# A change to a kernel

A Trainium2 kernel in raw Bass. Each change is traced through the code before it is run; then its result is given, and at the end why.

## The inputs

From the reference program:

~~~python
D_MODEL = 1024
BATCH = 1
SEQ = 1024
DEPTH = 1
N_BRANCH = 4
BW = 256
EPS = 1e-6
RWKV_HEADS = 4
RWKV_HEAD = BW // RWKV_HEADS
RWKV_DECAY_LORA = 64
RWKV_A_LORA = 64
RWKV_SHIFT_WIDTH = 3 * BW + RWKV_DECAY_LORA + RWKV_A_LORA
RWKV_LN_EPS = 64e-5
HGRN_HEADS = 4
HGRN_EXPAND = BW // HGRN_HEADS
HGRN_VHEAD = BW // HGRN_HEADS
HGRN_CHUNK = 64
RET_HEADS = 4
RET_VHEAD = BW // RET_HEADS
RET_QKHEAD = RET_VHEAD // 2
RET_QK = RET_HEADS * RET_QKHEAD
RET_CHUNK = 128
ROPE_BASE = 10000.0
LRU_BLOCKS = 4
LRU_BLOCK = BW // LRU_BLOCKS
CONV_WIDTH = 4
LRU_C = 8.0
IN_SPLITS = (
    BW, BW, BW, RWKV_DECAY_LORA, RWKV_A_LORA, BW,
    BW, BW, BW, BW,
    RET_QK, RET_QK, BW, BW,
    BW, BW,
    N_BRANCH * D_MODEL,
)
IN_WIDTH = sum(IN_SPLITS)
kernel_name = "hybrid_rwkv7_hgrn2_retnet_rglru_trunk"
~~~

The reference program's inputs, by name, type and shape:

~~~text
x: float32 [1, 1024, 1024]
c: float32 [1, 1024]
norm_g: float32 [1, 1024]
w_mod: float32 [1, 1024, 3072]
b_mod: float32 [1, 3072]
w_in: float32 [1, 1024, 7552]
rwkv_mu: float32 [1, 896]
rwkv_w0: float32 [1, 256]
rwkv_w2: float32 [1, 64, 256]
rwkv_a0: float32 [1, 256]
rwkv_a2: float32 [1, 64, 256]
rwkv_kk: float32 [1, 256]
rwkv_ka: float32 [1, 256]
rwkv_rk: float32 [1, 256]
rwkv_ln_g: float32 [1, 256]
rwkv_ln_b: float32 [1, 256]
hgrn_lb: float32 [1, 256]
hgrn_norm_g: float32 [1, 256]
ret_norm_g: float32 [1, 256]
lru_conv_w: float32 [1, 4, 256]
lru_conv_b: float32 [1, 256]
lru_wa: float32 [1, 4, 64, 64]
lru_ba: float32 [1, 256]
lru_wx: float32 [1, 4, 64, 64]
lru_bx: float32 [1, 256]
lru_lam: float32 [1, 256]
w_branch: float32 [1, 4, 256, 1024]
w_out: float32 [1, 1024, 1024]
final_g: float32 [1024]
~~~

## The kernel

This version passes the check below. Parts that the changes do not touch are left out, as marked.

~~~python
from contextlib import ExitStack
import numpy as np
import concourse.bass as bass
from concourse import mybir
F32 = mybir.dt.float32
F32R = mybir.dt.float32r
ACT = mybir.ActivationFunctionType
ALU = mybir.AluOpType
P = 128
T = 1024
D = 1024
BW = 256
KT = D // P
HALF = 512
NT = T // P
# ... lines 16 to 22 left out
BQ, BF, BI, BG = 9, 11, 13, 15
CQ, CK, CV, CG = 17, 18, 19, 21
DX, DG = 23, 25
MG = 27
# ... lines 27 to 43 left out
BULK_D = [DX, DX + 1, DG, DG + 1]
BULK_A = [AR, AR + 1, AK, AK + 1, AV, AV + 1, AWA]
BULK_C = [CQ, CK, CV, CV + 1, CG, CG + 1]
# ... lines 47 to 49 left out
MERGE_TILES = [(b, m) for b in MERGE_BRANCHES for m in range(D // P)]
BULK = (BULK_D + BULK_A + BULK_C + [MG + 8 * b + m for b, m in MERGE_TILES[:16]] + BULK_B1 + BULK_B2
        + [MG + 8 * b + m for b, m in MERGE_TILES[16:]])
BULK_AT = {ct: n for n, ct in enumerate(BULK)}
Y_SLOT = {3: 2, 2: 6, 0: 2, 1: 10}
MERGED = 16
def build(nc, ins, out_d):
    x_d, w_mod_d, w_in_d, w_branch_d, w_out_d = (ins[n] for n in ("x", "w_mod", "w_in", "w_branch", "w_out"))
    with ExitStack() as ctx:
        def sb(name, shape, dt=F32):
            return ctx.enter_context(nc.sbuf_tensor(name, shape, dt))
        def sem(name):
            return ctx.enter_context(nc.semaphore(name))
        counts = {}
        def after(s):
            counts[s.name] = counts.get(s.name, 0) + 1
            return counts[s.name]
        s_params_landed = sem("params_landed")
        s_x_landed = [sem(f"x_landed{i}") for i in range(8)]
# ... lines 69 to 71 left out
        s_w_landed = [sem(f"w_landed{i}") for i in range(2)]
# ... lines 73 to 84 stand in the diff
        s_xn_ready = sem("xn_ready")
# ... lines 86 to 88 left out
        s_mod_read = sem("mod_read")
# ... lines 90 to 94 left out
        s_squares = sem("squares")
        s_head_sums = sem("head_sums")
        s_roots = sem("roots")
# ... lines 98 to 149 left out
        s_cond_ready = sem("cond_ready")
# ... lines 151 to 157 stand in the diff
        s_lb_exp = sem("lb_exp")
# ... lines 159 to 161 left out
        s_lru_q_ready = sem("lru_q_ready")
# ... lines 163 to 173 stand in the diff
        s_lb_ready = sem("lb_ready")
# ... lines 175 to 186 left out
        s_h_rms = sem("h_rms")
# ... lines 188 to 193 stand in the diff
        w_hi = [sb(f"w_hi{i}", [P, 4, P], F32R) for i in range(2)]
# ... lines 195 to 204 left out
        def slot(i):
            return slots[:, i, :]
        def pair(i):
            return slots[:, i:i + 2, :]
        def pc(name, j=0):
            a = PCOL[name][0] + j
            return par[:, a:a + 1]
# ... lines 212 to 220 left out
        cond, ssq, rs, gs, sh = (small[:, a:a + 8] for a in (0, 8, 16, 24, 32))
        sp8, omlb, lball = small[:, 40:42], small[:, 42:44], small[:, 44:46]
        sc1, sc2, sc3, sc4 = (small[:, a:a + 2] for a in (46, 48, 50, 52))
# ... lines 224 to 228 left out
        hn_f32 = [st(HALF * i, HALF) for i in range(4)]
        scratch = st(2048, T)
# ... lines 231 to 237 left out
        Ep = st(0, 260).rearrange("p (g t) -> p g t", t=65)
# ... lines 239 to 269 left out
        block = ctx.enter_context(nc.Block())
# ... lines 271 to 283 stand in the diff
                    if bi >= 1:
                        sp.wait_ge(s_w_lo_ready, 2 * bi + p - 1)
                    src = w_in_d[0, p * 512:(p + 1) * 512, ct * P:(ct + 1) * P]
                    sp.dma_start(w_raw[p][:, :, :], src.rearrange("(k p) c -> p k c", p=P)).then_inc(
                        s_w_landed[p], 16)
                if ct >= MG:
                    b, m = MERGE_TILES[merge]
                    if merge >= 2:
                        sp.wait_ge(s_br_done, 2 * (merge - 1))
                    src = w_branch_d[0, b, :, m * P:(m + 1) * P]
                    sp.dma_start(w_branch[merge % 2][:, :, :], src.rearrange("(k p) c -> p k c", p=P)).then_inc(
                        s_w_branch_landed[merge % 2], 16)
                    merge += 1
        @block.gpsimd
# ... lines 298 to 303 stand in the diff
                        if p == 0:
                            pool.wait_ge(s_w_first_used, bi)
                        else:
                            pool.wait_ge(s_proj_done, 2 * bi)
                    nc.gpsimd.tensor_copy(w_hi[p][:, :, :], w_raw[p][:, :, :]).then_inc(s_w_hi_ready, 1)
                    pool.wait_ge(s_w_hi_ready, after(s_w_hi_ready))
                    nc.gpsimd.tensor_tensor(w_lo[p][:, :, :], w_raw[p][:, :, :],
                                            w_hi[p][:, :, :].bitcast(F32), ALU.subtract).then_inc(s_w_lo_ready, 1)
# ... lines 312 to 318 stand in the diff
                    ct = BULK[bi]
                    banks = (0, 1) if bi % 2 == 0 else (2, 3)
                    if state["after_merge"]:
                        pe.wait_ge(s_merged, 2 * state["merge"])
                        pe.wait_ge(s_evac, 2 * bi)
                        state["after_merge"] = False
# ... lines 325 to 339 stand in the diff
                                t0 = (4 * n + i4) * P
                                for k4 in range(4):
                                    k = 4 * p + k4
                                    for q, (h, w) in enumerate(((hn_hi, w_hi), (hn_lo, w_hi), (hn_hi, w_lo))):
                                        last = mm(o, h[:, k, t0:t0 + P], w[p][:, k4, :],
                                                  start=(p == 0 and i4 == 0 and k4 == 0 and q == 0),
# ... lines 346 to 377 stand in the diff
                if mi:
                    pe.wait_ge(s_merged, 2 * mi - 1 + n)
                for k in range(2):
                    last = mm(bank[2 + n][:, :], w_branch[mi % 2][:, k, :], slot(y + k)[:, n * HALF:(n + 1) * HALF],
                              start=(k == 0), stop=(k == 1))
                last.then_inc(s_br_done, 1)
                if n == 1:
                    state["merge"] += 1
                    state["after_merge"] = True
            pe.wait_ge(s_tables_landed, TAB_DMAS)
            for u in range(16):
# ... lines 389 to 394 stand in the diff
                    last = pe.transpose(bank[4 + u % 4][:, i4 * P:(i4 + 1) * P],
                                        slot(MERGED + 4 * n + i4)[:, k * P:(k + 1) * P], ident)
                last.then_inc(s_xn_turned, 1)
                if u == 3:
                    pe.wait_ge(s_mod_acc, 8)
                    pe.wait_ge(s_ones_ready, 1)
# ... lines 401 to 408 stand in the diff
                for g in range(2):
                    for n in range(2):
                        q = 4 + 2 * g + n
                        pe.wait_ge(s_hn_f32_ready, 16)
                        if j:
# ... lines 414 to 420 stand in the diff
                    for n in range(2):
# ... lines 422 to 424 left out
                            pe.wait_ge(s_gates_ready, 8 + 2 * g + n + 1)
# ... lines 426 to 432 stand in the diff
                    for n in range(2):
                        mm(bank[4 + 2 * j + n][:, :], blockones,
# ... lines 435 to 447 stand in the diff
                    i = 4 * n + i4
# ... lines 449 to 459 left out
            for i in range(NT):
# ... lines 461 to 474 left out
                                  skip_group_check=True)
# ... lines 476 to 482 stand in the diff
            def rwkv_products(i):
                ts = slice(i * P, (i + 1) * P)
# ... lines 485 to 495 left out
                turn(bank[5][:, 384:512], k_end[:, 2:4, :]).then_inc(s_a_tm2_done, 1)
                for par in range(2):
                    r = slice(64 * par, 64 * par + 64)
                    for a, src in enumerate((b_hat, k_hat)):
                        for j in range(2):
                            for c in range(2):
# ... lines 502 to 508 stand in the diff
                    for j in range(2):
# ... lines 510 to 513 left out
            def each(f):
                for h in range(4):
                    for c in range(2):
                        last = f(h, slice(64 * c, 64 * c + 64), c)
                return last
            def rwkv_inverse(i):
# ... lines 520 to 542 stand in the diff
# ... lines 543 to 553 left out
                for h in range(4):
                    r = slice(64 * (h % 2), 64 * (h % 2) + 64)
# ... lines 556 to 562 stand in the diff
                    hc = slice(h * C, (h + 1) * C)
# ... lines 564 to 567 left out
                for h in range(4):
                    r = slice(64 * (h % 2), 64 * (h % 2) + 64)
                    hc = slice(h * C, (h + 1) * C)
                    o = bank[5][r, (h // 2) * C:(h // 2 + 1) * C]
                    mm(o, tm2[rc, hc], u_sb[rc, hc], start=True, stop=False, skip_group_check=True)
# ... lines 573 to 579 stand in the diff
# ... lines 580 to 599 left out
            for i in range(NT):
# ... lines 601 to 608 left out
                for hh in range(2):
                    r = slice(64 * hh, 64 * hh + 64)
                    for j in range(2):
# ... lines 612 to 617 left out
                        for l in range(NLOW):
                            for nb in range(4):
# ... lines 620 to 622 left out
                                else:
                                    cs = slice(i * P + 32 * nb, i * P + 32 * nb + 32)
                                    lhs, rhs = slot(12 + j)[r, cs], slot(0 + j)[r, cs]
                                c0 = j * 192 + l * 32
# ... lines 627 to 634 stand in the diff
                    j, r = h // 2, slice(64 * (h % 2), 64 * (h % 2) + 64)
                    hc = slice(64 * h, 64 * h + 64)
# ... lines 637 to 643 left out
                for h in range(4):
                    j, r = h // 2, slice(64 * (h % 2), 64 * (h % 2) + 64)
# ... lines 646 to 658 stand in the diff
            for n in range(2):
                mm(bank[4 + n][:, :], st(2048, P), slot(3)[:, n * HALF:(n + 1) * HALF], start=True, stop=True).then_inc(s_gate_done, 1)
# ... lines 661 to 674 left out
        def _(act):
# ... lines 676 to 680 left out
            for g, name in enumerate(("lru_wa", "lru_wx")):
                for q in range(4):
                    j, r = q // 2, slice(64 * (q % 2), 64 * (q % 2) + 64)
                    act.dma_start(lru_w[r, 2 * g + j, r], ins[name][0, q, :, :]).then_inc(s_lru_w_landed, 16)
# ... lines 685 to 703 stand in the diff
                act.wait_ge(s_hn_hi_ready, after(s_hn_hi_ready))
            act.wait_ge(s_lam_abs, 1)
            nc.scalar.activation(sc2, sc1, ACT.Exp, scale=-1.0).then_inc(s_lam_exp, 1)
# ... lines 707 to 710 left out
            state = {"bi": 0, "merge": 0}
            def evac(count):
                for _ in range(count):
                    bi = state["bi"]
                    ct = BULK[bi]
                    banks = (0, 1) if bi % 2 == 0 else (2, 3)
                    for n in range(2):
                        act.wait_ge(s_proj_done, 2 * bi + n + 1)
                        src = bank[banks[n]][:, :]
                        if ct in TIME_MAJOR:
                            s0, j = TIME_MAJOR[ct]
                            dst = pair(s0).rearrange("p a t -> p (a t)").rearrange("p (i c) -> p i c", i=NT)
                            nc.scalar.activation(dst[:, 4 * n:4 * n + 4, j * P:(j + 1) * P],
                                                 src.rearrange("p (i c) -> p i c", c=P), ACT.Copy).then_inc(s_evac, 1)
                            act.wait_ge(s_evac, after(s_evac))
                        else:
                            nc.scalar.activation(slot(PROJ[ct])[:, halves(n)], src,
                                                 ACT.Silu if ct in GATED else ACT.Copy).then_inc(s_evac, 1)
                            act.wait_ge(s_evac, after(s_evac))
                    state["bi"] += 1
            def merge_gate():
                bi, mi = state["bi"], state["merge"]
                for n in range(2):
                    act.wait_ge(s_proj_done, 2 * bi + n + 1)
                    if mi:
                        act.wait_ge(s_merged, 2 * (mi - 1) + n + 1)
                    nc.scalar.activation(sig[n], bank[n][:, :], ACT.Sigmoid).then_inc(s_evac, 1)
                    act.wait_ge(s_evac, after(s_evac))
                state["bi"] += 1
                state["merge"] += 1
            act.wait_ge(s_mod_read, 2)
            evac(4)
            for j in range(2):
                for g, bias in enumerate(("ba", "bx")):
                    for n in range(2):
                        act.wait_ge(s_gates_done, 4 * j + 2 * g + n + 1)
                        dst = slot(j) if g == 0 else slot(14 + j)
                        nc.scalar.activation(dst[:, halves(n)], bank[4 + 2 * g + n][:, :], ACT.Sigmoid,
                                             bias=pc(bias, j)).then_inc(s_gates_ready, 1)
# ... lines 750 to 756 left out
            for j in range(2):
                act.wait_ge(s_lru_q_ready, j + 1)
                nc.scalar.activation(slot(6 + j), slot(6 + j), ACT.Sqrt, scale=2.0).then_inc(s_lru_mult, 1)
                act.wait_ge(s_lru_mult, after(s_lru_mult))
            evac(7)
# ... lines 762 to 767 stand in the diff
                    for n in range(2):
                        act.wait_ge(s_gates_done, 8 + 4 * j + 2 * g + n + 1)
                        dst = slot(j) if g == 0 else slot(14 + j)
                        nc.scalar.activation(dst[:, halves(n)], bank[4 + 2 * g + n][:, :], ACT.Sigmoid,
                                             bias=pc(bias, j)).then_inc(s_gates_ready, 1)
                        act.wait_ge(s_gates_ready, after(s_gates_ready))
            for j in range(2):
# ... lines 775 to 781 stand in the diff
                    nc.scalar.activation(slot(18 + j)[:, halves(n)], bank[4 + 2 * j + n][:, :], ACT.Sqrt)\
                        .then_inc(s_roots, 1)
# ... lines 784 to 792 stand in the diff
                                     bank[4 + n][:, :].rearrange("p (i c) -> p i c", c=P), ACT.Copy)\
                    .then_inc(s_kz_tm_ready, 1)
                act.wait_ge(s_kz_tm_ready, after(s_kz_tm_ready))
            for i in range(NT):
                act.wait_ge(s_ret_o_done, i + 1)
                nc.scalar.activation(pair(18)[:, :, i * P:(i + 1) * P],
                                     bank[7][:, 0:256].rearrange("p (j t) -> p j t", j=2), ACT.Copy)\
                    .then_inc(s_ret_o_ready, 1)
# ... lines 801 to 825 stand in the diff
                if i:
                    act.wait_ge(s_a_y_done, 4 * i)
# ... lines 828 to 833 stand in the diff
                act.wait_ge(s_a_tm2_done, i + 1)
                nc.scalar.activation(tm2, bank[5][:, :], ACT.Copy).then_inc(s_a_tm_ready, 1)
# ... lines 836 to 838 left out
                nc.scalar.activation(p_sb, bank[4][:, 0:256], ACT.Copy).then_inc(s_a_p_ready, 1)
# ... lines 840 to 846 left out
# ... lines 847 to 862 stand in the diff
            for j in range(2):
                nc.scalar.activation(slot(12 + j), slot(4 + j), ACT.Sigmoid, scale=-1.0).then_inc(s_b_k_sig, 1)
# ... lines 865 to 867 left out
            for j in range(2):
                act.wait_ge(s_b_f_ready, j + 1)
# ... lines 870 to 879 stand in the diff
# ... lines 880 to 885 left out
                if i + 1 < NT:
# ... lines 887 to 904 stand in the diff
                act.dma_start(slot(XR[i]), x_d[0, i * P:(i + 1) * P, :]).then_inc(s_xr_landed[i], 16)
            for tt in range(NT):
# ... lines 907 to 922 left out
        def _(dve):
# ... lines 924 to 932 left out
            nc.vector.tensor_tensor(sc1, lam, sc3, MAX).then_inc(s_lam_abs, 1)
            dve.wait_ge(s_lam_abs, after(s_lam_abs))
            lb = pcs("lb")
# ... lines 936 to 942 stand in the diff
# ... lines 943 to 952 left out
            nc.vector.tensor_tensor(sh, bank[0][:, 0:8], b_mod[:, 0:8], ADD).then_inc(s_mod_read, 1)
            dve.wait_ge(s_mod_read, after(s_mod_read))
            nc.vector.scalar_tensor_tensor(out=gs, in0=bank[0][:, 8:16], scalar=1.0, in1=b_mod[:, 8:16],
                                           op0=ADD, op1=ADD).then_inc(s_mod_read, 1)
            dve.wait_ge(s_mod_read, after(s_mod_read))
            nc.vector.tensor_tensor(gs, gs, pcs("norm_g"), MUL).then_inc(s_vector_step, 1)
# ... lines 959 to 977 stand in the diff
            nc.vector.reciprocal(sc1, sc1).then_inc(s_vector_step, 1)
            dve.wait_ge(s_vector_step, after(s_vector_step))
            nc.vector.tensor_tensor(sc1, sc1, sc2, MUL).then_inc(s_vector_step, 1)
            dve.wait_ge(s_vector_step, after(s_vector_step))
            nc.vector.tensor_tensor(sc2, sc1, sc1, MUL).then_inc(s_vector_step, 1)
# ... lines 983 to 1141 left out
            def normed(o, tmp, turn, gain, g, final):
                for j in range(2):
                    dve.wait_ge(s_roots, 4 * turn + 2 * j + 2)
                    nc.vector.reciprocal(slot(tmp + j), slot(tmp + j)).then_inc(s_vector_step, 1)
                    dve.wait_ge(s_vector_step, after(s_vector_step))
                    nc.vector.tensor_tensor(slot(o + j), slot(o + j), slot(tmp + j), MUL).then_inc(s_vector_step, 1)
                    dve.wait_ge(s_vector_step, after(s_vector_step))
# ... lines 1149 to 1160 stand in the diff
                b, m = MERGE_TILES[mi]
                bi = BULK_AT[MG + 8 * b + m]
                for n in range(2):
                    dve.wait_ge(s_evac, 2 * bi + n + 1)
                    dve.wait_ge(s_br_done, 2 * mi + n + 1)
                    o = slot(MERGED + m)[:, halves(n)]
                    if mi < 8:
                        nc.vector.tensor_tensor(o, sig[n], bank[2 + n][:, :], MUL).then_inc(s_merged, 1)
                        dve.wait_ge(s_merged, after(s_merged))
                    else:
                        nc.vector.tensor_tensor(sig[n], sig[n], bank[2 + n][:, :], MUL).then_inc(s_vector_step, 1)
                        dve.wait_ge(s_vector_step, after(s_vector_step))
                        nc.vector.tensor_tensor(o, o, sig[n], ADD).then_inc(s_merged, 1)
                        dve.wait_ge(s_merged, after(s_merged))
                state["merge"] += 1
            nc.vector.memset(G, 0.0).then_inc(s_a_g_zero, 1)
            dve.wait_ge(s_a_g_zero, after(s_a_g_zero))
            def prep(i):
# ... lines 1179 to 1198 left out
                dve.wait_ge(s_vector_step, after(s_vector_step))
# ... lines 1200 to 1205 stand in the diff
                    dve.wait_ge(s_a_m_done, 2 * i + par + 1)
# ... lines 1207 to 1336 left out
                dve.wait_ge(s_b_d_ready, after(s_b_d_ready))
# ... lines 1338 to 1345 stand in the diff
                    kk = k.rearrange("p j (n s) -> p j n s", s=2 * hl)
# ... lines 1347 to 1362 left out
            for i in range(NT):
# ... lines 1364 to 1404 left out
                merge()
            normed(6, 12, 3, "hgrn_g", 10, s_y_ready[1])
# ... lines 1407 to 1412 stand in the diff
                    dve.wait_ge(s_gate_acc, after(s_gate_acc))
                else:
                    nc.vector.scalar_tensor_tensor(out=slot(3), in0=slot(XR[k % 4]),
# ... lines 1416 to 1422 stand in the diff
# ... lines 1423 to 1427 left out
            for i in range(NT):
                dve.wait_ge(s_xr_landed[i % 4], 16 * (i // 4 + 1))
                for n in range(2):
                    dve.wait_ge(s_out_done, 2 * i + n + 1)
                    tmp = fin_tmp[:, halves(n)]
# ... lines 1433 to 1467 left out
    ks, qs = p[:, None] % 32, np.arange(32)[None]
# ... lines 1469 to 1508 left out
    ins = {n[3:]: nc.dram_tensor(n, v.shape, F32, kind="ExternalInput").ap() for n, v in arrays.items()}
# ... lines 1510 to 1513 left out
~~~

## The check

Each version is built for the chip and then run in the instruction-level simulator with its race detector on. The run must end, and the outputs must be finite and agree with the reference within bounds. A version can fail by a data race, a semaphore race, a deadlock, NaN or inf, wrong values, a read of memory that it has not written, or a refusal by the build. The simulator fills memory that was never written with NaN and refuses most reads of bytes that still belong to an earlier tile.

## Change 1, to the kernel above

~~~diff
--- before.py
+++ after.py
@@ -73,12 +73,14 @@
         s_br_done = sem("br_done")
         s_w_branch_landed = [sem(f"w_branch_landed{i}") for i in range(2)]
         s_lru_w_zero = sem("lru_w_zero")
+        s_hn_hi_ready = sem("hn_hi_ready")
+        s_hn_odd_ready = sem("hn_odd_ready")
         s_w_first_used = sem("w_first_used")
         s_proj_done = sem("proj_done")
         s_w_hi_ready = sem("w_hi_ready")
         s_merged = sem("merged")
         s_evac = sem("evac")
-        s_hn_lo_ready = sem("hn_lo_ready")
+        s_hn_even_ready = sem("hn_even_ready")
         s_y_ready = [sem(f"y_ready{i}") for i in range(4)]
         s_tables_landed = sem("tables_landed")
         s_hn_f32_ready = sem("hn_f32_ready")
@@ -151,7 +153,6 @@
         s_x_squares = sem("x_squares")
         s_x_rms = sem("x_rms")
         s_rs_ready = sem("rs_ready")
-        s_hn_hi_ready = sem("hn_hi_ready")
         s_lam_abs = sem("lam_abs")
         s_lam_exp = sem("lam_exp")
         s_lb_shifted = sem("lb_shifted")
@@ -163,11 +164,10 @@
         s_lru_mult = sem("lru_mult")
         s_a_mixed = sem("a_mixed")
         s_a_kk_ready = sem("a_kk_ready")
+        s_cos_landed = sem("cos_landed")
+        s_sin_landed = sem("sin_landed")
         s_a_b_ready = sem("a_b_ready")
-        s_cos_landed = sem("cos_landed")
-        s_a_norms_used = sem("a_norms_used")
-        s_sin_landed = sem("sin_landed")
-        s_c_out_ready = sem("c_out_ready")
+        s_a_starts_ready = sem("a_starts_ready")
         s_a_e_ready = sem("a_e_ready")
         s_a_y_part = sem("a_y_part")
         s_a_centred = sem("a_centred")
@@ -188,6 +188,7 @@
         s_out_ready = sem("out_ready")
         s_stored = [sem(f"stored{i}") for i in range(4)]
         s_vector_step = sem("vector_step")
+        s_a_norms_used = sem("a_norms_used")
         hn_hi = sb("hn_hi", [P, KT, T], F32R)
         hn_lo = sb("hn_lo", [P, KT, T], F32R)
         w_raw = [sb(f"w_raw{i}", [P, 4, P]) for i in range(2)]
@@ -271,13 +272,15 @@
         @block.sync
         def _(sp):
             sp.dma_start(par[:, :], ins["params"]).then_inc(s_params_landed, 16)
-            for i in range(NT):
+            for i in range(NT // 2):
                 sp.dma_start(slot(MERGED + i), x_d[0, i * P:(i + 1) * P, :]).then_inc(s_x_landed[i], 16)
             for k in range(KT):
                 if k >= 4:
                     sp.wait_ge(s_mod_acc, k - 3)
                 sp.dma_start(w_mod[k % 4], w_mod_d[0, k * P:(k + 1) * P, 0:2 * D]).then_inc(
                     s_w_mod_landed[k % 4], 16)
+            for i in range(NT // 2, NT):
+                sp.dma_start(slot(MERGED + i), x_d[0, i * P:(i + 1) * P, :]).then_inc(s_x_landed[i], 16)
             merge = 0
             for bi, ct in enumerate(BULK):
                 for p in range(2):
@@ -298,6 +301,11 @@
         def _(pool):
             nc.gpsimd.memset(lru_w[:, :, :], 0.0).then_inc(s_lru_w_zero, 1)
             for bi in range(len(BULK)):
+                if bi == 1:
+                    for u in range(1, 16, 2):
+                        o = (slice(None), u % 8, slice((u // 8) * HALF, (u // 8 + 1) * HALF))
+                        pool.wait_ge(s_hn_hi_ready, u + 1)
+                        nc.gpsimd.tensor_tensor(hn_lo[o], hn_f32[u % 4], hn_hi[o].bitcast(F32), ALU.subtract).then_inc(s_hn_odd_ready, 1)
                 for p in range(2):
                     pool.wait_ge(s_w_landed[p], 16 * (bi + 1))
                     if bi >= 1:
@@ -312,7 +320,7 @@
         @block.tensor
         def _(pe):
             mm = pe.matmul
-            state = {"bi": 0, "merge": 0, "after_merge": False}
+            state = {"bi": 0, "merge": 0, "piece": 0, "after_merge": False}
             def project(count):
                 for _ in range(count):
                     bi = state["bi"]
@@ -325,15 +333,16 @@
                     elif bi >= 2:
                         pe.wait_ge(s_evac, 2 * bi - 2)
                     stream(bi, ct, banks)
-            def stream(bi, ct, banks, parts=(0, 1, 2, 3)):
+            def stream(bi, ct, banks, parts=(0, 1, 2, 3), ks=(0, 1, 2, 3)):
                 for p in range(2):
                     for n in range(2):
                         if 2 * p + n not in parts:
                             continue
-                        if n == 0:
+                        if (n == 0 or bi == 0) and 0 in ks:
                             pe.wait_ge(s_w_lo_ready, 2 * bi + p + 1)
                         if bi == 0:
-                            pe.wait_ge(s_hn_lo_ready, 8 * n + 4 * (p + 1))
+                            pe.wait_ge(s_hn_even_ready, 4 * n + 2 * (p + 1))
+                            pe.wait_ge(s_hn_odd_ready, 4 * n + 2 * (p + 1))
                         if ct in TIME_MAJOR:
                             for i4 in range(4):
                                 o = bank[banks[n]][:, i4 * P:(i4 + 1) * P]
@@ -346,32 +355,38 @@
                                                   stop=(p == 1 and k4 == 3 and q == 2), skip_group_check=True)
                         else:
                             o = bank[banks[n]][:, :]
-                            for k4 in range(4):
+                            for k4 in ks:
                                 k = 4 * p + k4
                                 for q, (h, w) in enumerate(((hn_hi, w_hi), (hn_lo, w_hi), (hn_hi, w_lo))):
                                     last = mm(o, w[p][:, k4, :], h[:, k, n * HALF:(n + 1) * HALF],
                                               start=(p == 0 and k4 == 0 and q == 0),
                                               stop=(p == 1 and k4 == 3 and q == 2))
+                        if 3 not in ks:
+                            continue
                         if p == 1:
                             last.then_inc(s_proj_done, 1)
                         elif n == 1:
                             last.then_inc(s_w_first_used, 1)
-                if 3 in parts:
+                if 3 in parts and 3 in ks:
                     state["bi"] += 1
             def project_part(part):
                 bi = state["bi"]
                 if part == 0:
                     pe.wait_ge(s_evac, 2 * bi - 2)
                 stream(bi, BULK[bi], (0, 1) if bi % 2 == 0 else (2, 3), (part,))
-            def merge_part(part):
+            def fill(count):
+                for _ in range(count):
+                    merge_piece(state["piece"] % 10)
+                    state["piece"] += 1
+            def merge_piece(piece):
                 bi, mi = state["bi"], state["merge"]
-                if part < 4:
-                    if part == 0:
+                if piece < 8:
+                    if piece == 0:
                         pe.wait_ge(s_evac, 2 * bi)
-                    stream(bi, BULK[bi], (0, 1), (part,))
+                    stream(bi, BULK[bi], (0, 1), (piece // 2,), (0, 1) if piece % 2 == 0 else (2, 3))
                     return
                 b, m = MERGE_TILES[mi]
-                n, y = part - 4, Y_SLOT[b]
+                n, y = piece - 8, Y_SLOT[b]
                 if n == 0:
                     pe.wait_ge(s_w_branch_landed[mi % 2], 16 * (mi // 2 + 1))
                     pe.wait_ge(s_y_ready[b], 2)
@@ -389,6 +404,9 @@
                 n, k = u // 8, u % 8
                 if u >= 4:
                     pe.wait_ge(s_hn_f32_ready, u - 3)
+                if u == 12:
+                    stream(0, BULK[0], (0, 1), (0,))
+                    stream(0, BULK[0], (0, 1), (2,))
                 if k == 0:
                     pe.wait_ge(s_xn_ready, 4 * (n + 1))
                 for i4 in range(4):
@@ -401,8 +419,10 @@
                     for m in range(16):
                         last = mm(bank[0][:, m:m + 1], acc[:, m * P:(m + 1) * P], ones, start=True, stop=True)
                     last.then_inc(s_mod_done, 1)
-            pe.wait_ge(s_mod_read, 2)
-            project(4)
+                    pe.wait_ge(s_mod_read, 2)
+            stream(0, BULK[0], (0, 1), (1,))
+            stream(0, BULK[0], (0, 1), (3,))
+            project(3)
             pe.wait_ge(s_lru_w_landed, 128)
             for j in range(2):
                 pe.wait_ge(s_conv_ready, j + 1)
@@ -414,7 +434,7 @@
                             pe.wait_ge(s_gates_ready, 2 * g + n + 1)
                         mm(bank[q][:, :], lru_w[:, 2 * g + j, :], slot(4 + j)[:, n * HALF:(n + 1) * HALF],
                            start=True, stop=True).then_inc(s_gates_done, 1)
-            project(7)
+            project(8)
             pe.wait_ge(s_a_tanh, 1)
             for j in range(2):
                 for g in range(2):
@@ -426,7 +446,7 @@
                         r = slice(64 * g, 64 * g + 64)
                         mm(bank[4 + 2 * g + n][:, :], wa2[r, j * P:(j + 1) * P],
                            slot(16)[r, n * HALF:(n + 1) * HALF], start=True, stop=True).then_inc(s_gates_done, 1)
-            project(2)
+            project(1)
             def head_sums(src, turn):
                 for j in range(2):
                     pe.wait_ge(s_squares, 2 * turn + j + 1)
@@ -435,13 +455,14 @@
                            slot(src + j)[:, n * HALF:(n + 1) * HALF], start=True, stop=True).then_inc(s_head_sums, 1)
             pe.wait_ge(s_gates_ready, 16)
             head_sums(18, 0)
-            project(2)
+            project(1)
             pe.wait_ge(s_roots, 4)
             for q in range(2):
                 for n in range(2):
                     pe.wait_ge(s_evac, 2 * (BULK_AT[CK] + 1))
                     mm(bank[4 + 2 * q + n][:, :], tb("perm"), slot(20 + q)[:, n * HALF:(n + 1) * HALF],
                        start=True, stop=True).then_inc(s_rot_done, 1)
+            project(1)
             pe.wait_ge(s_kz_ready, 1)
             for n in range(2):
                 for i4 in range(4):
@@ -476,7 +497,9 @@
                 last.then_inc(s_ret_o_done, 1)
                 if i + 1 < NT:
                     pe.wait_ge(s_ret_r_ready, i + 2)
+            fill(2)
             head_sums(16, 1)
+            fill(2)
             pe.wait_ge(s_roots, 8)
             def turn(o, src):
                 return pe.transpose(o, src, ident)
@@ -502,7 +525,7 @@
                                 last = mm(bank[6 + par][64 * c:64 * c + 64, (2 * a + j) * P:(2 * a + j + 1) * P],
                                           src[r, 2 * j + c, :], a_r[r, 2 * j + c, :, :], start=True, stop=True)
                     last.then_inc(s_a_m_done, 1)
-                merge_part(0)
+                fill(2 if i else 0)
                 pe.wait_ge(s_a_tm_ready, 2 * i + 2)
                 for par in range(2):
                     r = slice(64 * par, 64 * par + 64)
@@ -520,23 +543,24 @@
                 for l in range(1, 6):
                     pe.wait_ge(s_a_x_ready, 6 * i + l)
                     each(lambda h, r, c: mm(bank[5][r, h * C:(h + 1) * C], m13(h)[r, 0:C], xx[r, 0, h, :], start=True, stop=True)).then_inc(s_a_v_done, 1)
-                    merge_part(l)
+                    fill(1 if i or l > 1 else 0)
                     pe.wait_ge(s_a_v_ready, 5 * i + l)
                     if l < 5:
                         each(lambda h, r, c: mm(bank[6][r, h * C:(h + 1) * C], xx[r, 1, h, :], v_lev[r, h, :],
                                                 start=True, stop=True))
                     each(lambda h, r, c: mm(bank[6][r, 256 + h * C:256 + (h + 1) * C], v_lev[r, h, :], xx[r, 1, h, :], start=True, stop=True)).then_inc(s_a_dx_done, 1)
+                    fill(1 if i or l > 1 else 0)
                 each(lambda h, r, c: mm(bank[4][r, h * C:(h + 1) * C], m24(h)[r, 0:C], tm1[r, h * C:(h + 1) * C], start=True, stop=True)).then_inc(s_a_p_done, 1)
                 pe.wait_ge(s_a_x_ready, 6 * i + 6)
                 each(lambda h, r, c: mm(bank[6 + c][64 * (h % 2):64 * (h % 2) + 64, (h // 2) * C:(h // 2 + 1) * C], tm1[r, 256 + h * C:256 + (h + 1) * C], xx[r, 1, h, :], start=True, stop=True)).then_inc(s_a_w_done, 1)
-                merge_part(0)
+                fill(1)
                 pe.wait_ge(s_a_p_ready, i + 1)
                 each(lambda h, r, c: mm(bank[5][r, h * C:(h + 1) * C], xx[r, 1, h, :], p_sb[r, h * C:(h + 1) * C], start=True, stop=True)).then_inc(s_a_u_done, 1)
             def rwkv_chunk(i, c):
                 n = 2 * i + c
                 rc = slice(64 * c, 64 * c + 64)
                 if c == 0:
-                    merge_part(1)
+                    fill(1)
                 pe.wait_ge(s_a_w_ready, 2 * i + 2)
                 pe.wait_ge(s_a_u_ready, i + 1)
                 if n:
@@ -556,7 +580,7 @@
                     last = mm(bank[4][r, (h // 2) * C:(h // 2 + 1) * C], G[r, (h // 2) * C:(h // 2 + 1) * C],
                               a_r[r, 2 * (h // 2) + c, 1, :], start=True, stop=True)
                 last.then_inc(s_a_y_done, 1)
-                merge_part(2 + 2 * c)
+                fill(1)
                 pe.wait_ge(s_a_sa_ready, 2 * n + 2)
                 for h in range(4):
                     r = slice(64 * (h % 2), 64 * (h % 2) + 64)
@@ -573,7 +597,7 @@
                     last = mm(o, tm2[rc, 256 + h * C:256 + (h + 1) * C], tm1[rc, hc], start=False, stop=True,
                               skip_group_check=True)
                 last.then_inc(s_a_gnew_done, 1)
-                merge_part(3 + 2 * c)
+                fill(1 if c == 0 else 3)
             for i in range(NT):
                 rwkv_products(i)
                 rwkv_inverse(i)
@@ -627,8 +651,7 @@
                                 last = mm(bank[4 + hh][32 * nb:32 * nb + 32, c0:c0 + 32], lhs, rhs, start=True,
                                           stop=True, tile_position=(64 * hh, 32 * nb))
                     last.then_inc(s_b_scores_done, 1)
-                merge_part(0)
-                merge_part(1)
+                fill(4)
                 pe.wait_ge(s_b_p_ready, i + 1)
                 pe.wait_ge(s_b_s_ready, 2 * i + 1)
                 for h in range(4):
@@ -646,13 +669,10 @@
                     hc = slice(64 * h, 64 * h + 64)
                     last = mm(bank[6][r, 384 + j * 64:448 + j * 64], ke_tm[:, hc], v_b[:, i, hc], start=True, stop=True)
                 last.then_inc(s_b_snew_done, 1)
-                for part in range(2, 6):
-                    merge_part(part)
+                fill(6 if i + 1 < NT else 3)
             pe.wait_ge(s_b_s_ready, 17)
             head_sums(12, 3)
-            for _ in range(8):
-                for part in range(6):
-                    merge_part(part)
+            fill(83)
             pe.wait_ge(s_gate_acc, 8)
             pe.wait_ge(s_roots, 16)
             pe.wait_ge(s_ones2_ready, 1)
@@ -685,19 +705,29 @@
             act.wait_ge(s_params_landed, 16)
             nc.scalar.activation(cond, pcs("c"), ACT.Silu).then_inc(s_cond_ready, 1)
             act.wait_ge(s_cond_ready, after(s_cond_ready))
-            for i in range(NT):
-                act.wait_ge(s_x_landed[i], 16)
-                nc.scalar.activation(scratch, slot(MERGED + i), ACT.Square, accum_out=ssq[:, i:i + 1])\
-                    .then_inc(s_x_squares, 1)
-                act.wait_ge(s_x_squares, after(s_x_squares))
-            nc.scalar.activation(rs, ssq, ACT.Sqrt, scale=1.0 / D, bias=pc("eps")).then_inc(s_x_rms, 1)
-            act.wait_ge(s_x_rms, after(s_x_rms))
-            act.wait_ge(s_rs_ready, 1)
-            for i in range(NT):
-                nc.scalar.activation(slot(MERGED + i), slot(MERGED + i), ACT.Copy, scale=rs[:, i:i + 1])\
-                    .then_inc(s_xn_ready, 1)
-                act.wait_ge(s_xn_ready, after(s_xn_ready))
+            def squares_of_x(n):
+                for i in range(4 * n, 4 * n + 4):
+                    act.wait_ge(s_x_landed[i], 16)
+                    nc.scalar.activation(scratch, slot(MERGED + i), ACT.Square, accum_out=ssq[:, i:i + 1])\
+                        .then_inc(s_x_squares, 1)
+                    act.wait_ge(s_x_squares, after(s_x_squares))
+                half = slice(4 * n, 4 * n + 4)
+                nc.scalar.activation(rs[:, half], ssq[:, half], ACT.Sqrt, scale=1.0 / D, bias=pc("eps"))\
+                    .then_inc(s_x_rms, 1)
+                act.wait_ge(s_x_rms, after(s_x_rms))
+            def normalise_x(n):
+                act.wait_ge(s_rs_ready, n + 1)
+                for i in range(4 * n, 4 * n + 4):
+                    nc.scalar.activation(slot(MERGED + i), slot(MERGED + i), ACT.Copy, scale=rs[:, i:i + 1])\
+                        .then_inc(s_xn_ready, 1)
+                    act.wait_ge(s_xn_ready, after(s_xn_ready))
+            squares_of_x(0)
+            normalise_x(0)
             for u in range(16):
+                if u == 4:
+                    squares_of_x(1)
+                if u == 8:
+                    normalise_x(1)
                 n, k = u // 8, u % 8
                 act.wait_ge(s_hn_f32_ready, u + 1)
                 nc.scalar.activation(hn_hi[:, k, halves(n)], hn_f32[u % 4], ACT.Copy).then_inc(s_hn_hi_ready, 1)
@@ -762,6 +792,7 @@
             act.wait_ge(s_a_mixed, 7)
             nc.scalar.activation(slot(16)[0:64, :], slot(16)[0:64, :], ACT.Tanh).then_inc(s_a_tanh, 1)
             act.wait_ge(s_a_tanh, after(s_a_tanh))
+            evac(1)
             act.wait_ge(s_y_ready[3], 2)
             for j in range(2):
                 for g, bias in enumerate(("w0", "a0")):
@@ -775,7 +806,9 @@
                 act.wait_ge(s_a_kk_ready, j + 1)
                 nc.scalar.activation(slot(18 + j), slot(4 + j), ACT.Square).then_inc(s_squares, 1)
                 act.wait_ge(s_squares, after(s_squares))
-            evac(2)
+            act.dma_start(slot(16), ins["cos"]).then_inc(s_cos_landed, 16)
+            act.dma_start(slot(17), ins["sin"]).then_inc(s_sin_landed, 16)
+            evac(1)
             for j in range(2):
                 for n in range(2):
                     act.wait_ge(s_head_sums, 2 * j + n + 1)
@@ -784,9 +817,6 @@
                     act.wait_ge(s_roots, after(s_roots))
             act.wait_ge(s_a_b_ready, 2)
             evac(2)
-            act.dma_start(slot(16), ins["cos"]).then_inc(s_cos_landed, 16)
-            act.wait_ge(s_a_norms_used, 2)
-            act.dma_start(slot(17), ins["sin"]).then_inc(s_sin_landed, 16)
             for n in range(2):
                 act.wait_ge(s_kz_turned, n + 1)
                 nc.scalar.activation(kz_tm[:, 4 * n:4 * n + 4, :],
@@ -801,25 +831,24 @@
                 act.wait_ge(s_ret_o_ready, after(s_ret_o_ready))
                 if i % 4 == 3:
                     evac(1)
-            def square_and_root(src, tmp, turn, scale, eps):
+            def squares(src, tmp):
                 for j in range(2):
                     nc.scalar.activation(slot(tmp + j), slot(src + j), ACT.Square).then_inc(s_squares, 1)
                     act.wait_ge(s_squares, after(s_squares))
+            def roots(tmp, turn, scale, eps):
                 for j in range(2):
                     act.wait_ge(s_head_sums, 4 * turn + 2 * j + 2)
                     for n in range(2):
                         nc.scalar.activation(slot(tmp + j)[:, halves(n)], bank[4 + 2 * j + n][:, :],
                                              ACT.Sqrt, scale=scale, bias=pc(eps)).then_inc(s_roots, 1)
                         act.wait_ge(s_roots, after(s_roots))
-            square_and_root(18, 16, 1, 1.0 / 64, "eps")
-            for i in range(NT):
+            def decays(i):
                 ts = slice(i * P, (i + 1) * P)
                 b4 = pair(0)[:, :, ts].rearrange("p j (c t) -> p j c t", t=C)
                 if i:
                     act.wait_ge(s_a_g_ready, 4 * i)
                 else:
-                    act.wait_ge(s_a_b_ready, 2)
-                    act.wait_ge(s_c_out_ready, 2)
+                    act.wait_ge(s_a_starts_ready, 1)
                 nc.scalar.activation(Ep.rearrange("p (j c) t -> p j c t", c=2)[:, :, :, 1:65], b4, ACT.Exp)\
                     .then_inc(s_a_e_ready, 1)
                 act.wait_ge(s_a_e_ready, after(s_a_e_ready))
@@ -828,6 +857,10 @@
                 nc.scalar.activation(Em.rearrange("p (j c) t -> p j c t", c=2), b4, ACT.Exp, scale=-1.0)\
                     .then_inc(s_a_e_ready, 1)
                 act.wait_ge(s_a_e_ready, after(s_a_e_ready))
+            squares(18, 16)
+            decays(0)
+            roots(16, 1, 1.0 / 64, "eps")
+            for i in range(NT):
                 act.wait_ge(s_a_tm1_done, i + 1)
                 nc.scalar.activation(tm1, bank[4][:, :], ACT.Copy).then_inc(s_a_tm_ready, 1)
                 act.wait_ge(s_a_tm_ready, after(s_a_tm_ready))
@@ -847,16 +880,18 @@
                 nc.scalar.activation(u_sb, bank[5][:, 0:256], ACT.Copy).then_inc(s_a_u_ready, 1)
                 act.wait_ge(s_a_u_ready, after(s_a_u_ready))
                 for c in range(2):
-                    if c == 1:
-                        merge_gate()
                     act.wait_ge(s_a_y_done, 4 * i + 2 * c + 1)
                     nc.scalar.activation(pair(4)[:, :, i * P + c * C:i * P + (c + 1) * C],
                                          bank[4][:, 0:P].rearrange("p (j t) -> p j t", j=2), ACT.Copy)\
                         .then_inc(s_a_y_part, 1)
                     act.wait_ge(s_a_y_part, after(s_a_y_part))
+                if i + 1 < NT:
+                    decays(i + 1)
+                merge_gate()
             evac(4)
             act.wait_ge(s_a_centred, 4)
-            square_and_root(4, 6, 2, 1.0 / 64, "ln_eps")
+            squares(4, 6)
+            roots(6, 2, 1.0 / 64, "ln_eps")
             act.wait_ge(s_lb_ready, 1)
             act.wait_ge(s_y_ready[0], 2)
             evac(2)
@@ -870,10 +905,10 @@
                 nc.scalar.activation(slot(4 + j), slot(4 + j), ACT.Ln).then_inc(s_b_lnf, 1)
                 act.wait_ge(s_b_lnf, after(s_b_lnf))
             act.dma_start(reset, ins["reset128"]).then_inc(s_reset128_landed, 16)
-            evac(4)
             act.wait_ge(s_b_d_ready, 1)
             nc.scalar.activation(dz[:, :, :, :], dz[:, :, :, :], ACT.Exp).then_inc(s_b_e_ready, 1)
             act.wait_ge(s_b_e_ready, after(s_b_e_ready))
+            evac(4)
             for i in range(NT):
                 act.wait_ge(s_b_scores_done, 2 * i + 1)
                 nc.scalar.activation(ke_tm, bank[6][:, 0:256], ACT.Copy).then_inc(s_b_ke_ready, 1)
@@ -887,18 +922,21 @@
                     act.wait_ge(s_b_d_ready, i + 2)
                     nc.scalar.activation(dz[:, :, :, :], dz[:, :, :, :], ACT.Exp).then_inc(s_b_e_ready, 1)
                     act.wait_ge(s_b_e_ready, after(s_b_e_ready))
-                merge_gate()
-            square_and_root(6, 12, 3, 1.0 / 64, "eps")
+                    merge_gate()
+            squares(6, 12)
+            merge_gate()
+            roots(12, 3, 1.0 / 64, "eps")
             act.wait_ge(s_y_ready[1], 2)
             act.dma_start(slot(2), ins["b_gate"].partition_broadcast(P)).then_inc(s_b_gate_landed, 16)
             act.dma_start(final_g, ins["final_g"].partition_broadcast(P)).then_inc(s_final_g_landed, 16)
             for k in range(KT):
                 if k >= 4:
                     act.wait_ge(s_gate_acc, k - 3)
+                    merge_gate()
                 act.dma_start(slot(XR[k % 4]), w_mod_d[0, k * P:(k + 1) * P, 2 * D:3 * D]).then_inc(
                     s_w_mod_landed[k % 4], 16)
                 act.dma_start(slot(OUT_W[k]), w_out_d[0, k * P:(k + 1) * P, :]).then_inc(s_x_landed[k], 16)
-            for _ in range(8):
+            for _ in range(4):
                 merge_gate()
             for i in range(4):
                 act.wait_ge(s_gate_acc, 8)
@@ -936,7 +974,7 @@
             nc.vector.tensor_tensor(sc4, lb, lb, SUB).then_inc(s_lb_shifted, 1)
             dve.wait_ge(s_lb_shifted, after(s_lb_shifted))
             dve.wait_ge(s_x_rms, 1)
-            nc.vector.reciprocal(rs, rs).then_inc(s_rs_ready, 1)
+            nc.vector.reciprocal(rs[:, 0:4], rs[:, 0:4]).then_inc(s_rs_ready, 1)
             dve.wait_ge(s_rs_ready, after(s_rs_ready))
             dve.wait_ge(s_cond_ready, 1)
             for k in range(KT):
@@ -959,19 +997,25 @@
             dve.wait_ge(s_vector_step, after(s_vector_step))
             for u in range(17):
                 if u < 16:
+                    if u == 8:
+                        dve.wait_ge(s_x_rms, 2)
+                        nc.vector.reciprocal(rs[:, 4:8], rs[:, 4:8]).then_inc(s_rs_ready, 1)
+                        dve.wait_ge(s_rs_ready, after(s_rs_ready))
                     dve.wait_ge(s_xn_turned, u + 1)
-                    if u >= 4:
-                        dve.wait_ge(s_hn_lo_ready, u - 3)
+                    if u >= 4 and u % 2 == 0:
+                        dve.wait_ge(s_hn_even_ready, (u - 4) // 2 + 1)
+                    elif u >= 4:
+                        dve.wait_ge(s_hn_odd_ready, (u - 4) // 2 + 1)
                     nc.vector.tensor_scalar(hn_f32[u % 4], bank[4 + u % 4][:, :], gs[:, u % 8:u % 8 + 1],
                                             sh[:, u % 8:u % 8 + 1], MUL, ADD).then_inc(s_hn_f32_ready, 1)
                     dve.wait_ge(s_hn_f32_ready, after(s_hn_f32_ready))
-                if u >= 1:
+                if u % 2 == 1:
                     v = u - 1
                     dve.wait_ge(s_hn_hi_ready, v + 1)
                     o = (slice(None), v % 8, halves(v // 8))
                     nc.vector.tensor_tensor(hn_lo[o], hn_f32[v % 4], hn_hi[o].bitcast(F32), SUB)\
-                        .then_inc(s_hn_lo_ready, 1)
-                    dve.wait_ge(s_hn_lo_ready, after(s_hn_lo_ready))
+                        .then_inc(s_hn_even_ready, 1)
+                    dve.wait_ge(s_hn_even_ready, after(s_hn_even_ready))
             dve.wait_ge(s_lam_exp, 1)
             nc.vector.tensor_scalar(sc1, sc2, 2.0, None, ADD).then_inc(s_vector_step, 1)
             dve.wait_ge(s_vector_step, after(s_vector_step))
@@ -1149,12 +1193,8 @@
                     nc.vector.scalar_tensor_tensor(out=slot(g + j), in0=slot(o + j), scalar=pc(gain, j),
                                                    in1=slot(g + j), op0=MUL, op1=MUL).then_inc(final, 1)
                     dve.wait_ge(final, after(final))
-            dve.wait_ge(s_evac, 2 * (BULK_AT[CG] + 2))
-            normed(18, 16, 1, "ret_g", 6, s_y_ready[2])
-            nc.vector.memset(sc1, 0.0).then_inc(s_c_out_ready, 1)
-            dve.wait_ge(s_c_out_ready, after(s_c_out_ready))
-            nc.vector.memset(Ep[:, :, 0:1], 1.0).then_inc(s_c_out_ready, 1)
-            dve.wait_ge(s_c_out_ready, after(s_c_out_ready))
+            nc.vector.memset(Ep[:, :, 0:1], 1.0).then_inc(s_a_starts_ready, 1)
+            dve.wait_ge(s_a_starts_ready, after(s_a_starts_ready))
             state = {"merge": 0}
             def merge():
                 mi = state["merge"]
@@ -1200,6 +1240,8 @@
                 nc.vector.tensor_tensor(k_end, k_hat, e_end, MUL).then_inc(s_a_ends_ready, 1)
                 dve.wait_ge(s_a_ends_ready, after(s_a_ends_ready))
             prep(0)
+            dve.wait_ge(s_evac, 2 * (BULK_AT[CG] + 2))
+            normed(18, 16, 1, "ret_g", 6, s_y_ready[2])
             for i in range(NT):
                 m_b = tb("m_rwkv").unsqueeze(1).to_broadcast([P, 4, P])
                 for par in range(2):
@@ -1338,8 +1380,6 @@
             def decayed(i):
                 tsl = slice(i * P, (i + 1) * P)
                 dve.wait_ge(s_b_e_ready, i + 1)
-                if i == 0:
-                    dve.wait_ge(s_evac, 2 * (BULK_AT[BG] + 2))
                 q, k = pair(0)[:, :, tsl], pair(12)[:, :, tsl]
                 for li, hl in enumerate(LEVELS):
                     zz = dz[:, li, :, :].rearrange("p j (n s) -> p j n s", s=2 * hl)
@@ -1407,6 +1447,8 @@
             nc.vector.memset(st(2048, P), 1.0).then_inc(s_ones2_ready, 1)
             dve.wait_ge(s_ones2_ready, after(s_ones2_ready))
             for k in range(KT):
+                if k >= 4:
+                    merge()
                 dve.wait_ge(s_w_mod_landed[k % 4], 32 + 16 * (k // 4 + 1))
                 if k == 0:
                     nc.vector.tensor_scalar(slot(3), slot(XR[0]), cond[:, 0:1], None, MUL).then_inc(s_gate_acc, 1)
@@ -1416,7 +1458,7 @@
                                                    scalar=cond[:, k:k + 1], in1=slot(3), op0=MUL, op1=ADD)\
                         .then_inc(s_gate_acc, 1)
                     dve.wait_ge(s_gate_acc, after(s_gate_acc))
-            for _ in range(8):
+            for _ in range(4):
                 merge()
             dve.wait_ge(s_b_gate_landed, 16)
             for n in range(2):
~~~

### Trace

1. The diff, hunk by hunk.
 - Semaphores: `s_hn_lo_ready` is split into `s_hn_even_ready` and `s_hn_odd_ready`; `s_c_out_ready` goes; `s_a_starts_ready` is new.
 - SP: the x DMAs for tiles 4..7 move behind the w_mod DMAs.
 - Pool: at `bi == 1`, eight subtractions for odd u.
 - PE `stream`: gains `ks`; merge work becomes ten pieces per tile, driven by `fill`.
 - PE start: bank 0's first projection at `u == 12`; mod_read wait inside u==3; projects 4/7/2/2 become 1+3/8/1/1/1.
 - PE loops: `fill` counts in RWKV, HGRN and the tail.
 - ACT: x squares and normalisation in halves; one evac earlier; cos/sin DMAs earlier, without the `s_a_norms_used` wait; `squares`, `decays` and `roots` split; merge gates and `evac(4)` moved.
 - DVE: rs reciprocal in halves; even hn_lo only; the Ep memset and `prep(0)` ahead of the retnet norm; the BG wait gone; four merges inside the gate loop.

2. Startup x halves. SP's tiles 4..7 sit behind k=7, which waits for `s_mod_acc` 4. Does the DVE need those tiles to produce it? DVE waits for `s_x_rms` 1, which `squares_of_x(0)` gives from tiles 0..3, then accumulates. No cycle. ACT runs `squares_of_x(1)` at u==4 (`s_x_rms` 2). DVE at u==8 waits for 2 and increments `s_rs_ready` to 2. ACT at u==8 waits for that, and then `s_xn_ready` reaches 8 for PE's u=8. DVE's u=7 needed `s_hn_hi_ready` 7, which ACT gives before its u==8. `rs[:, 0:4]` and `rs[:, 4:8]` are disjoint.

3. Even/odd lo parts. DVE at u=1,3,..,15 writes v=0,2,..,14. Pool writes u=1,3,..,15. Ring reuse at DVE u=4 needs even 1 (v=0); u=5 needs odd 1 (u=1); u=15 needs odd 6 (u=11). All match `u % 4`. The lo result implies hi was done, so ACT's read of `hn_f32` is covered too.
 PE's waits of `4n+2(p+1)`: n=0,p=1 gives 4 (u up to 6 and 7); n=1,p=0 gives 6 (10 and 11); n=1,p=1 gives 8. Correct.
 DVE no longer waits for the last Pool read. PE's stream for n=1,p=1 waits for odd 8 before the first bank-1 result, so work that follows the evacuation is ordered behind Pool.
 Pool's operands are all SBUF, in the same F32/F32R form as `w_lo`. Each core reads its own partitions and nothing Pool has just written, so the Trainium skill's warning about GPSIMD cores does not bite.

4. First projection. At u==12 PE has passed the `s_mod_read` 2 wait, so bank 0 is free of mod readers. Parts 0 and 2 go to bank 0, then 1 and 3 to bank 1. Each bank's first matmul has start true (`p == 0 and k4 == 0 and q == 0`). No other group of the bank is open, as the PSUM page of the Trainium skill requires. `s_proj_done` is 1 after part 2 and 2 after part 3; `s_w_first_used` becomes 1 after part 1. Pool's bi=1 waits of 1 and 2 are met. Pool's bi=0 weights precede the odd loop, so PE's wait on `s_w_lo_ready` does not close a cycle.

5. Project counts: 1+3+8+1+1+1 = 15, plus two in the retnet loop = 17 = 4+7+6. ACT: 4+7+1+1+2+2 = 17. bi=11 waits for `s_evac` 20 and bi=12 for 22, both met by `evac(7)` (22). bi=13 needs 24, given by the first `evac(1)`. The rotation needs 26 (CK), given by the second. No cycle.

6. Fill counts. Before RWKV: 4. i=0: 0 + 8 + 1 + 7 = 16. i>=1: 2 + 10 + 1 + 7 = 20. Total 4+16+7*20 = 160 = 16 tiles. HGRN: 7*10+7 = 77, then 83, total 160. Sum 320 = 32 tiles.
 Split streams: ks (0,1) holds the start and the weight wait, (2,3) the stop and the increment; state advances only with part 3 and ks 3.

7. RWKV deadlock question. Pieces 6,7 of tile 2i fall at l=3, 8,9 at l=4, and piece 0 of the next tile at l=5, where PE waits for the gate evacuation. The first `merge_gate` is in a left-out line. If it stood behind `s_a_p_done`, PE would stop at l=5. Left-out 840-846 fit exactly the waits and the two w copies that `s_a_w_ready` 2i+2 needs, while 836-838 have one line to spare before the p copy. That position needs only pieces up to 7, so it runs. This is an inference.
 Second tile: piece 17 follows `s_a_gnew_done` of c=1. ACT then waits for `s_a_g_ready` 4(i+1) in `decays`, and gates. PE's piece 0 of i+1 waits on that gate, which needs no later PE work. `decays` keeps the same g_ready guard on Ep and Em.

8. `decays(0)` and Ep. ACT has passed `s_ret_o_done` 8, so PE's retnet reads are done, and `s_a_starts_ready` puts it behind earlier DVE work, including the cumulative slots 0 and 1. DVE's own memset of Ep column 0 no longer stands behind a roots wait. Whether PE's last retnet operand shares st(0,260) depends on left-out layout and waits. `prep(0)` needs `s_a_e_ready`, which ACT gives before `roots`; PE's head sums need only `squares`. So normed after prep cannot deadlock. The removed sc1 memset looks like a marker.

9. cos/sin. Slot 16's PE reader is finished: ACT waited for `s_gates_done` 16. Slot 17's former guard, `s_a_norms_used` 2, is gone. ACT now has `s_a_kk_ready` 2 only. Whether DVE still uses slot 17 as a temporary is in left-out lines. The early evacuation of CQ has the same uncertainty. The printed norm path uses slots 18 and 19 and reads 4 and 5, not 17.

10. HGRN. Evac counts 4+2+4 = 10 = AG plus four B pairs. `decayed(0)` no longer waits for BG, which the printed code uses in `normed(..., 10, ...)` after the loop. Its q in slots 0,1 is safe if BQ is among the first six; that order is left out. v_b on PE is read after `fill(4)`, whose piece 0 waits for `s_evac` 2*bi, covering all ten.

11. Tail. After HGRN PE stands at piece 7. ACT does `squares` before `merge_gate`, so `head_sums(12, 3)` runs, then piece 7, then the gate, then `roots`. Tile 24 piece 8 waits for `s_y_ready[1]`, given by normed after DVE merge 23; that merge also ends PE's reads of slots 2 and 3 before the b_gate DMA. k=4: ACT waits for gate_acc 1, gates tile 24, then issues the DMA; DVE merges 24, then waits for the landing. Gates 4+4 and merges 4+4 make 8.

12. Weighing. Every printed count closes and no printed cycle exists. The riskiest new access is the sin DMA into slot 17 after only `s_a_kk_ready`; the printed DVE lines show no slot 17 use at that point, though no printed line proves it. Next come the Ep memset and the dropped BG wait; a fault there would be a race. The forecast is a pass, with those left-out lines as its doubt.

Verdict before the run: it passes the check (chance of passing: 64 in 100).

### Result

The version passed the check.

## Why change 1 passed

A near version deadlocked:

~~~text
DeadlockException: Deadlock detected!
simulate(): machine quiescent with 45 timeline(s) still parked — deadlock:
  core 0 I-1037: parked on SemWait { wait: SyncWait { sync_type: semaphore, id: 135, ant_name: Some("xn_ready"), wait_mode: sem_ge_imm, wait_value: Some(8), wait_reg: None }, receive_overhead_ns: 29 }
  core 0 I-389: parked on SemWait 
~~~

From that version to this one:

~~~diff
--- before.py
+++ after.py
@@ -998,9 +998,9 @@
             for u in range(17):
                 if u < 16:
-                    dve.wait_ge(s_xn_turned, u + 1)
                     if u == 8:
                         dve.wait_ge(s_x_rms, 2)
                         nc.vector.reciprocal(rs[:, 4:8], rs[:, 4:8]).then_inc(s_rs_ready, 1)
                         dve.wait_ge(s_rs_ready, after(s_rs_ready))
+                    dve.wait_ge(s_xn_turned, u + 1)
                     if u >= 4 and u % 2 == 0:
                         dve.wait_ge(s_hn_even_ready, (u - 4) // 2 + 1)
@@ -1448,4 +1448,6 @@
             dve.wait_ge(s_ones2_ready, after(s_ones2_ready))
             for k in range(KT):
+                if k >= 4:
+                    merge()
                 dve.wait_ge(s_w_mod_landed[k % 4], 32 + 16 * (k // 4 + 1))
                 if k == 0:
@@ -1457,5 +1459,5 @@
                         .then_inc(s_gate_acc, 1)
                     dve.wait_ge(s_gate_acc, after(s_gate_acc))
-            for _ in range(8):
+            for _ in range(4):
                 merge()
             dve.wait_ge(s_b_gate_landed, 16)
~~~

The startup could most easily have broken at u = 8. PE waits for `s_xn_ready` 8 before its second-half transposes. ACT reaches 8 in `normalise_x(1)`, after `act.wait_ge(s_rs_ready, n + 1)`, so it needs 2. DVE gives that 2 with the `rs[:, 4:8]` reciprocal, which now stands before `dve.wait_ge(s_xn_turned, u + 1)`.

In the near version DVE waited for `s_xn_turned` 9 first. PE gives 9 only after its `s_xn_ready` 8 wait, so PE, ACT and DVE waited in a ring. The message's park on `xn_ready` with value 8 is that link; I-1037 is likely PE's wait, as the message names no engine. The rule is the code's own: an engine's in-order wait may not precede the increment it depends on.

The near version held a second ring, which the first hid (not run). At k = 5 ACT's `merge_gate()` for tile 25 waits for `s_merged` 49, from the merge of tile 24. DVE merged only after its k loop, and its k = 5 waits for a DMA that ACT issues after that gate. The added `merge()` for `k >= 4` breaks it, with four merges left after the loop. The pass says nothing about a chip run.

The trace in hindsight. Step 2 decided it: it followed `s_x_rms` 2, `s_rs_ready` 2 and `s_xn_ready` 8 round all three engines. It did not say that the reciprocal stands before the `s_xn_turned` wait, the order on which the case turns. Step 11 closed the tail ring by tracing gate 24, its DMA, then merge 24. Step 7's gate position was inferred from left-out lines; steps 8, 9 and 10 left the Ep overlap, slot 17 and the BG and BQ order open. Step 11's branch order for tile 24 also rests on a list not printed. The pass settles these doubts for the simulator's check. Step 12 ranked the sin DMA riskiest, while the near version broke at the startup order.

To carry over. When a whole-tensor step is split into halves inside a pipelined loop, check that each engine issues the second half's increment before any wait that depends on it, and repeat the check where gates and merges are interleaved with DMA waits.
